# A change to a kernel

A Trainium2 kernel in Tile for eight cores. Each change is traced through the code before it is run; then its result is given, and at the end why.

## The inputs

From the reference program:

~~~python
D_MODEL = 1024
BATCH = 1
SEQ = 512
DEPTH = 1
MEM_LEN = 256
A_HEADS = 8
A_HEAD_DIM = 64
A_WIDTH = A_HEADS * A_HEAD_DIM
MOBA_BLOCK = 256
MOBA_TOPK = 3
Q_BLOCK = 128
G_HEADS = 4
G_WIDTH = D_MODEL - A_WIDTH
G_HEAD_V = G_WIDTH // G_HEADS
G_KEY_WIDTH = G_WIDTH // 2
G_HEAD_K = G_KEY_WIDTH // G_HEADS
G_GATE_RANK = 16
G_GATE_NORM = 16.0
G_CHUNK = 64
MIX_WIDTH = A_WIDTH + G_WIDTH
IN_SPLITS = (A_WIDTH, A_WIDTH, A_WIDTH, G_KEY_WIDTH, G_KEY_WIDTH, G_WIDTH, G_GATE_RANK, G_WIDTH)
IN_COLS = 3 * A_WIDTH + 2 * G_KEY_WIDTH + G_WIDTH + G_GATE_RANK + G_WIDTH
X_HEADS = 4
X_HEAD_DIM = D_MODEL // X_HEADS
D_FF = 4 * D_MODEL
RP_BUCKETS = 32
RP_MAX_DIST = 128
EPS = 1e-6
kernel_name = "hybrid_moba_gla_xattn_block"
_drawn_inputs = setup_float32
def setup_float32(seed: int = 0) -> dict:
    key = jax.random.key(0)
    ks = jax.random.split(key, 20)
    def nrm(k, shape, scale):
        return jax.random.normal(k, shape, jnp.float32) * scale
    def gain(k, shape):
        return 1.0 + 0.05 * jax.random.normal(k, shape, jnp.float32)
    L = DEPTH
    return {
        "x": nrm(ks[0], (BATCH, SEQ, D_MODEL), 1.0),
        "mem": nrm(ks[1], (BATCH, MEM_LEN, D_MODEL), 1.0),
        "rp_table": nrm(ks[2], (RP_BUCKETS, A_HEADS), 0.5),
        "norm_mix": gain(ks[3], (L, D_MODEL)),
        "w_in": nrm(ks[4], (L, D_MODEL, IN_COLS), D_MODEL ** -0.5),
        "w_gate_up": nrm(ks[5], (L, G_GATE_RANK, G_KEY_WIDTH), G_GATE_RANK ** -0.5),
        "b_gate": nrm(ks[6], (L, G_KEY_WIDTH), 0.1),
        "g_norm": gain(ks[7], (L, G_HEAD_V)),
        "w_out": nrm(ks[8], (L, MIX_WIDTH, D_MODEL), MIX_WIDTH ** -0.5),
        "norm_xattn": gain(ks[9], (L, D_MODEL)),
        "norm_mem": gain(ks[10], (L, D_MODEL)),
        "w_xq": nrm(ks[11], (L, D_MODEL, D_MODEL), D_MODEL ** -0.5),
        "w_xkv": nrm(ks[12], (L, D_MODEL, 2 * D_MODEL), D_MODEL ** -0.5),
        "w_xo": nrm(ks[13], (L, D_MODEL, D_MODEL), D_MODEL ** -0.5),
        "norm_mlp": gain(ks[14], (L, D_MODEL)),
        "w_up": nrm(ks[15], (L, D_MODEL, D_FF), D_MODEL ** -0.5),
        "w_down": nrm(ks[16], (L, D_FF, D_MODEL), D_FF ** -0.5),
        "norm_final": gain(ks[17], (D_MODEL,)),
    }
def setup_float32(seed=0):
    import zlib
    import numpy as np
    out = dict(_drawn_inputs(seed))
    spreads = {}
    factors = {'b_gate': 2.946, 'norm_xattn': 8.0, 'norm_mem': 7.622, 'norm_mlp': 6.148}
    for name, (base, spread) in spreads.items():
        noise = np.random.default_rng([zlib.crc32(name.encode()), seed]).standard_normal(out[name].shape)
        drawn = base * np.exp(spread * noise) if base else spread * noise
        out[name] = __import__('jax').numpy.asarray(drawn.astype(out[name].dtype))
    for name, factor in factors.items():
        out[name] = (out[name] * factor).astype(out[name].dtype)
    return out
def setup_inputs():
    return {k: jnp.asarray(v).astype(jnp.bfloat16) for k, v in setup_float32(0).items()}
~~~

## The kernel

This version passes the check below.

~~~python
import numpy as np
import ml_dtypes
from concourse import mybir
import concourse.bass as bass
BF = mybir.dt.bfloat16
HF = mybir.dt.float16
F32 = mybir.dt.float32
ACT = mybir.ActivationFunctionType
ALU = mybir.AluOpType
AX = mybir.AxisListType
ET = mybir.EngineType
GROUPS = [list(range(8))]
EPS = 1e-6
NEG = -30000.0
ORDER = (
    "xT0 ssq0 xT1 ssq1 vps0 ev0 gp xT2 xT3 ev1 ssq2 ssq3 gmix vps1 sC ev3 ev2 r0 C0 gsb rb gcol C1 sB rbc "
    "B0 hankd gxs cC hank sA zp mss mp rcl sV0 mr ab mT B1 A0 sV1 ee l1 mb A1 mn grc kp0 qp0 scan nb3 er "
    "qkg qp1 lg D2 sg mbc E3a E3b qaT E3d kaT grc2 V0 E3c wqT0 KuT dec kvT0 kup wqT1 sp3 kun D1 E1 sp1 v0 "
    "m3 kq1 m1 e1 KdT QiT KQ1 sp2 E2 sp0 m2 e3 V1 QoT V2 v1 KoT QdT kq0 m0 e0 ap0 v2 skq1 n3 up ap1 n1 "
    "KQ0 at0 V3 pT1 e2 skq0 S at1 pT3 v3 og0 n0 og1 PT1 n2 sq0 PT3 pT0 ss0 pT2 sq1 PT0 lnv0 rn0 ss1 oa0 "
    "aTm0 lnv1 ogg1 ogg0 kp1 PT2 aTg0 oa1 kvT1 rn1 aTg1 vo0 aTm1 vo1 VO0 VO1 "
).split()
CHOICE = {'ev0': 'V', 'ev1': 'V', 'sC': 'V', 'ev3': 'V', 'ev2': 'V', 'sB': 'V', 'gxs': 'G', 'sA': 'V', 'rcl': 'G', 'sV0': 'G', 'mT': 'V', 'sV1': 'G', 'grc': 'G', 'D2': 'G', 'grc2': 'G', 'wqT0': 'A', 'wqT1': 'A', 'QiT': 'G', 'QoT': 'V', 'KoT': 'G', 'PT1': 'A', 'PT3': 'V', 'PT0': 'A', 'aTm0': 'A', 'PT2': 'V', 'aTm1': 'A'}
def input_shard_spec():
    all8 = ("core_a", "core_b", "hbm")
    four = ("core_a", "core_b")
    return {
        "mem": (None, "hbm", None),
        "rp_table": (None, all8),
        "w_gate_up": (None, None, four),
        "b_gate": (None, four),
        "g_norm": (None, "hbm"),
        "w_xq": (None, None, four),
        "w_xo": (None, four, None),
        "w_out": (None, None, all8),
        "w_up": (None, None, all8),
        "w_down": (None, all8, None),
    }
def _bucket(d):
    if d < 16:
        return d
    large = 16 + int(np.float32(np.log(np.float32(d) / np.float32(16)) / np.float32(np.log(128 / 16)) * np.float32(16)))
    return min(large, 31)
def _consts():
    bf = ml_dtypes.bfloat16
    ident = np.eye(128)
    pair = np.tile(np.eye(32), (4, 4))
    causal = np.triu(np.ones((128, 128)))
    c = np.concatenate([ident, np.ones((128, 128)), causal, pair, np.fliplr(ident)], axis=1).astype(np.float16)
    e = np.zeros((33, 640))
    for s in range(639):
        d = 638 - s - 127
        if d < 0:
            e[32, s] = NEG
        else:
            e[_bucket(d), s] += 1.0
            e[31, s] -= 1.0
    return c, ident.astype(bf), e.astype(bf)
def kernel(tc, ins, outs):
    nc = tc.nc
    with tc.sbuf_pool(name="sb", bufs=1) as sb, tc.psum_pool(name="ps", bufs=8) as pp:
        with tc.manual_schedule(engines={ET.PE, ET.Activation, ET.DVE, ET.Pool, ET.SP}):
            _body(tc, nc, ins, outs, sb, pp)
def _body(tc, nc, ins, outs, sb, pp):
    out = outs[0]
    cst_np, identb_np, e_np = _consts()
    cst_d = nc.inline_tensor(cst_np, name="cst_tab")
    identb_d = nc.inline_tensor(identb_np, name="identb_tab")
    e_d = nc.inline_tensor(e_np, name="e_tab")
    V, A, P, T, Q = nc.vector, nc.scalar, nc.gpsimd, nc.tensor, nc.sync
    def psf(name, shape=(128, 512)):
        return pp.tile(list(shape), F32, name=name, tag="ps")
    def psb(name, shape=(128, 1024), dt=HF):
        return pp.tile(list(shape), dt, name=name, tag="ps")
    def st(name, shape, dt=BF, tag=None):
        return sb.tile(list(shape), dt, name=name, tag=tag or name)
    x_sb = st("x_sb", (128, 4, 1024))
    identb = st("identb", (128, 128))
    cst = st("cst", (128, 640), HF)
    wC = st("wC", (128, 8, 80))
    wB = st("wB", (128, 8, 2, 64))
    wAV = st("wAV", (128, 8, 5, 64))
    gC = st("gC", (128, 8, 80), HF)
    gB = st("gB", (128, 8, 2, 64), HF)
    gA = st("gA", (128, 8, 2, 64), HF)
    gV = st("gV", (128, 8, 3, 64), HF)
    identh = st("identh", (128, 128), HF)
    rh = st("rh", (128, 4), HF)
    mrh = st("mrh", (128, 1), HF)
    vec = st("vec", (32, 128))
    vmx = st("vmx", (8, 128))
    wgu = st("wgu", (128, 128))
    tab = st("tab", (33, 1))
    esb = st("esb", (33, 640))
    gf = st("gf", (128, 256))
    xs = st("xs", (128, 4, 128))
    mem_sb = st("mem_sb", (128, 1024))
    wxk = st("wxk", (128, 8, 256))
    wxv = st("wxv", (128, 8, 256))
    wxq = st("wxq", (128, 8, 256))
    wxo = st("wxo", (128, 2, 1024))
    wo = st("wo", (128, 8, 128))
    x_r = ins["x"][0].rearrange("(i p) d -> p i d", p=128)
    w_in = ins["w_in"][0]
    zz = st("zz", (128, 512))
    V.memset(zz[:], 0.0)
    V.memset(tab[:], 1.0)
    V.memset(vec[:], 0.0)
    A.dma_start(out=identb[:], in_=identb_d[:, :])
    P.dma_start(out=vmx[:], in_=ins["norm_mix"][0].rearrange("(k p) -> k p", p=128))
    A.preload_act_table_set("natural_log_exp_and_others")
    P.dma_start(out=tab[0:32, :], in_=ins["rp_table"][:, :])
    P.dma_start(out=wgu[64:80, :].rearrange("p (u c) -> p u c", u=2),
                in_=ins["w_gate_up"][0].unsqueeze(1).to_broadcast([16, 2, 64]))
    P.dma_start(out=vec[24:25, :].rearrange("p (u c) -> p u c", u=2),
                in_=ins["b_gate"][:, :].unsqueeze(1).to_broadcast([1, 2, 64]))
    P.dma_start(out=vec[25:26, 0:64], in_=ins["g_norm"][:, :])
    for n, nm in enumerate(["norm_mem", "norm_xattn", "norm_mlp"]):
        P.dma_start(out=vec[8 * n:8 * n + 8, :], in_=ins[nm][0].rearrange("(k p) -> k p", p=128))
    P.dma_start(out=cst[:], in_=cst_d[:, :])
    Q.dma_start(out=x_sb[:, 0, :], in_=x_r[:, 0, :])
    Q.dma_start(out=x_sb[:, 1, :], in_=x_r[:, 1, :])
    Q.dma_start(out=esb[:], in_=e_d[:, :])
    Q.dma_start(out=x_sb[:, 2:4, :], in_=x_r[:, 2:4, :])
    pid = Q.partition_id()
    half_id = pid % 2
    quad = pid // 2
    w_in_k = w_in.rearrange("(k p) c -> p k c", p=128)
    wkv_k = ins["w_xkv"][0].rearrange("(k p) c -> p k c", p=128)
    Q.dma_start(out=wC[:, :, 0:64], in_=w_in_k[:, :, bass.ds(pid * 64 + 2576, 64)])
    Q.dma_start(out=wC[:, :, 64:80], in_=w_in_k[:, :, 2560:2576])
    for u in range(2):
        Q.dma_start(out=wB[:, :, u, :], in_=w_in_k[:, :, bass.ds(quad * 64 + 1536 + 256 * u, 64)])
    Q.dma_start(out=mem_sb[:], in_=ins["mem"][0])
    for u in range(2):
        Q.dma_start(out=wAV[:, :, u, :], in_=w_in_k[:, :, bass.ds(pid * 64 + 512 * u, 64)])
    Q.dma_start(out=wxk[:], in_=wkv_k[:, :, bass.ds(quad * 256, 256)])
    Q.dma_start(out=wAV[:, :, 2, :], in_=w_in_k[:, :, bass.ds(pid * 64 + 1024, 64)])
    Q.dma_start(out=wAV[:, :, 3, :], in_=w_in_k[:, :, bass.ds(pid * 64 + 2048, 64)])
    Q.dma_start(out=wAV[:, :, 4, :], in_=w_in_k[:, :, bass.ds(pid * 64 + (2048 + 64) - half_id * 128, 64)])
    Q.dma_start(out=wxq[:], in_=ins["w_xq"][0].rearrange("(k p) c -> p k c", p=128))
    Q.dma_start(out=wxv[:], in_=wkv_k[:, :, bass.ds(quad * 256 + 1024, 256)])
    Q.dma_start(out=wxo[:], in_=ins["w_xo"][0].rearrange("(k p) c -> p k c", p=128))
    Q.dma_start(out=xs[:], in_=x_r[:, :, bass.ds(pid * 128, 128)])
    Q.dma_start(out=wo[0:64, :, :], in_=ins["w_out"][0][0:512, :].rearrange("(r p) c -> p r c", p=64))
    Q.dma_start(out=wo[64:128, :, :], in_=ins["w_out"][0][512:1024, :].rearrange("(r p) c -> p r c", p=64))
    ident = identh[:]
    P.tensor_copy(identh[:], identb[:])
    ones = cst[:, 128:256]
    causal = cst[:, 256:384]
    pairh = cst[:, 384:512]
    anti = cst[:, 512:640]
    nfill = [0]
    def fill(n, cols=512):
        nfill[0] += 1
        fp = psf(f"fill{nfill[0]}")
        for _ in range(n):
            T.matmul(fp[:, 0:cols], lhsT=zz[:, 0:128], rhs=zz[:, 0:cols], start=True, stop=True)
    eps = st("eps", (128, 1), F32)
    V.memset(eps[:], EPS)
    sgn = st("sgn", (128, 2), F32)
    V.memset(sgn[0:64, 0:1], 1.0 / 16)
    V.memset(sgn[64:128, 0:1], -1.0 / 16)
    V.memset(sgn[0:64, 1:2], 0.125)
    V.memset(sgn[64:128, 1:2], 1.0)
    at = [st(f"at{h}", (128, 256), HF) for h in range(2)]
    for h in range(2):
        V.memset(at[h][:], 0.0)
    nb3 = st("nb3", (128, 4), F32)
    V.memset(nb3[:], 0.0)
    rcl = st("rcl", (64, 512), HF)
    ob = st("ob", (128, 1))
    V.memset(ob[:], 1.0)
    gmix = st("gmix", (128, 8), F32)
    hT = st("hT", (128, 8, 512))
    ssq = st("ssq", (128, 4), F32)
    gcol = st("gcol", (128, 32), F32)
    gmem, gxa, gml = (gcol[:, 8 * n:8 * n + 8] for n in range(3))
    bgate = gcol[:, 24:25]
    gnorm = gcol[0:64, 25:26]
    rbc = st("rbc", (128, 512), F32)
    gsb = st("gsb", (1, 640))
    hank = st("hank", (128, 512))
    cC = st("cC", (80, 512), HF)
    mT = st("mT", (128, 8, 128), HF)
    gxs = st("gxs", (128, 8), F32)
    mbc = st("mbc", (128, 128), F32)
    mss = st("mss", (128, 1), F32)
    kvT = st("kvT", (128, 2, 2, 128), HF)
    wqT = st("wqT", (128, 2, 1024), BF)
    KQ = [st(f"KQ{h}", (128, 4, 128), HF) for h in range(2)]
    VO = [st(f"VO{a}", (128, 2, 2, 128), HF) for a in range(2)]
    aT = [st(f"aT{h}", (128, 256), HF) for h in range(2)]
    PT = st("PT", (128, 4, 512), HF)
    v_sb = st("v_sb", (128, 4, 192), HF)
    qkg = st("qkg", (128, 512), HF)
    qaT = st("qaT", (64, 512), HF)
    kaT = st("kaT", (64, 512), HF)
    ab = st("ab", (128, 512), F32)
    mn = st("mn", (128, 512), F32)
    ee = st("ee", (128, 512), F32)
    l1 = st("l1", (128, 512), F32)
    B = st("B", (128, 512), F32)
    D1 = st("D1", (128, 512), F32, tag="ab")
    D2 = st("D2", (128, 4, 64), F32)
    E1 = st("E1", (128, 512))
    E2 = st("E2", (128, 4, 64), HF)
    E3 = st("E3", (128, 4, 128), HF)
    er = st("er", (64, 512), F32)
    lg = st("lg", (64, 512), F32)
    sg = st("sg", (64, 512), HF)
    grc = st("grc", (64, 512), HF)
    QdT = st("QdT", (64, 512))
    KdT = st("KdT", (64, 512))
    QoT = st("QoT", (64, 4, 64), HF)
    KoT = st("KoT", (64, 4, 64), HF)
    QiT = st("QiT", (64, 3, 128), HF)
    KuT = st("KuT", (64, 3, 128), HF)
    dec = st("dec", (64, 2), F32)
    kun = st("kun", (128, 3, 64), HF)
    S = st("S", (64, 3, 128), HF)
    sq = [st(f"sq{h}", (128, 256), HF) for h in range(2)]
    ogg = [st(f"ogg{h}", (64, 256), F32) for h in range(2)]
    lnv = [st(f"lnv{h}", (64, 256), F32) for h in range(2)]
    rn = [st(f"rn{h}", (64, 256), F32) for h in range(2)]
    Bc = B[:].rearrange("p (c t) -> p c t", c=4)
    B4 = B[:].rearrange("p (c u t) -> p c u t", c=4, u=2)
    B8 = B[:].rearrange("p (s t) -> p s t", s=8)
    g4 = qkg[:].rearrange("p (c u t) -> p c u t", c=4, u=2)
    gc = qkg[:].rearrange("p (c t) -> p c t", c=4)
    pe = [st(f"pe{i}", (128, 128 * (i + 1)), HF) for i in range(4)]
    sm = [st(f"sm{i}", (128, 1), F32) for i in range(4)]
    nm = [st(f"nm{i}", (128, 1), F32) for i in range(4)]
    rc = [st(f"rc{i}", (128, 1), F32) for i in range(4)]
    ps, rr = {}, {}
    ENG = {"A": A, "V": V, "G": P}
    def copy(eng, dst, src_):
        if eng is A:
            A.copy(dst, src_)
        else:
            eng.tensor_copy(dst, src_)
    def rstd_of(s, name, n, scale, half=None):
        ln = st(name + "_ln", (128, n), F32)
        A.activation(ln[:], s, ACT.Ln, bias=eps[:], scale=scale)
        r = st(name + "_r", (128, n), F32)
        if half is not None:
            A.activation(half[:], ln[:], ACT.Exp, scale=-0.5)
        A.activation(r[:], ln[:], ACT.Exp, scale=-0.5)
        return r
    ops = {}
    def op(f, name=None):
        ops[name or f.__name__.strip("_")] = f
        return f
    def mk_x(i):
        def xT(e):
            tp = ps[f"xT{i}"] = psb(f"xT{i}", dt=BF)
            for k in range(8):
                T.transpose(tp[:, 128 * k:128 * k + 128], x_sb[:, i, 128 * k:128 * k + 128], identb[:])
        def ev(e):
            copy(e, hT[:, :, 128 * i:128 * i + 128], ps[f"xT{i}"][:].rearrange("p (k t) -> p k t", k=8))
        def sqx(e):
            junk = sb.tile([128, 1024], BF, name="junk", tag="junk", bufs=2)
            A.activation(junk[:], x_sb[:, i, :], ACT.Square, accum_out=ssq[:, i:i + 1])
        op(xT, f"xT{i}")
        op(ev, f"ev{i}")
        op(sqx, f"ssq{i}")
    for i in range(4):
        mk_x(i)
    @op
    def vps0(e):
        ps["vps0"] = psb("vps0", dt=BF)
        T.transpose(ps["vps0"][:, 0:8], vmx[:], identb[0:8, 0:8])
    op(lambda e: V.tensor_copy(gmix[:], ps["vps0"][:, 0:8]), "gmix")
    @op
    def gp(e):
        ps["gp0"], ps["gp1"] = psf("gp0"), psf("gp1")
        T.matmul(ps["gp0"][0:1, 0:512], lhsT=tab[:], rhs=esb[:, 0:512], start=True, stop=True)
        T.matmul(ps["gp1"][0:1, 0:128], lhsT=tab[:], rhs=esb[:, 512:640], start=True, stop=True)
    @op
    def _gsb(e):
        A.copy(gsb[:, 0:512], ps["gp0"][0:1, :])
        A.copy(gsb[:, 512:640], ps["gp1"][0:1, 0:128])
    @op
    def hankd(e):
        g_ap = gsb[:]
        P.dma_start(out=hank[:], in_=bass.AP(g_ap.tensor, g_ap.offset, [list(g_ap.ap[0]), [1, 128], [1, 512]]))
    op(lambda e: None, "hank")
    @op
    def r0(e):
        rr["r0"] = rstd_of(ssq[:], "x0", 4, 1.0 / 1024, rh)
    def gain(dst, src_, w):
        return lambda e: e.tensor_tensor(dst, src_, gmix[:].unsqueeze(2).to_broadcast([128, 8, w]), ALU.mult)
    op(gain(gC[:], wC[:], 80), "sC")
    op(gain(gB[:].rearrange("p k u c -> p k (u c)"), wB[:].rearrange("p k u c -> p k (u c)"), 128), "sB")
    op(gain(gA[:].rearrange("p k u c -> p k (u c)"), wAV[:, :, 0:2, :].rearrange("p k u c -> p k (u c)"), 128), "sA")
    op(gain(gV[:, :, 0, :], wAV[:, :, 2, :], 64), "sV0")
    op(gain(gV[:, :, 1:3, :].rearrange("p k u c -> p k (u c)"), wAV[:, :, 3:5, :].rearrange("p k u c -> p k (u c)"), 128), "sV1")
    @op
    def vps1(e):
        ps["vps1"] = psb("vps1", dt=BF)
        T.transpose(ps["vps1"][:, 0:32], vec[0:32, :], identb[0:32, 0:32])
    op(lambda e: A.copy(gcol[:], ps["vps1"][:, 0:32]), "gcol")
    def proj_c(hf):
        if hf == 0:
            ps["pC"] = psf("pC")
        for k in range(8):
            T.matmul(ps["pC"][0:80, 256 * hf:256 * hf + 256], lhsT=gC[:, k, :], rhs=hT[:, k, 256 * hf:256 * hf + 256],
                     start=(k == 0), stop=(k == 7))
    op(lambda e: proj_c(0), "C0")
    op(lambda e: proj_c(1), "C1")
    @op
    def rb(e):
        ps["rb"] = psf("rb_ps")
        for i in range(4):
            T.matmul(ps["rb"][:, 128 * i:128 * i + 128], lhsT=rh[:, i:i + 1].to_broadcast([128, 128]), rhs=ident, start=True, stop=True)
    op(lambda e: A.copy(rbc[:], ps["rb"][:]), "rbc")
    op(lambda e: V.tensor_tensor(cC[:], ps["pC"][0:80, :], rbc[0:80, :], ALU.mult), "cC")
    def proj_b(ks):
        if 0 in ks:
            ps["pB"] = psf("pB")
        for k in ks:
            T.matmul(ps["pB"][:], lhsT=gB[:, k, :, :], rhs=hT[:, k, :], start=(k == 0), stop=(k == 7))
    op(lambda e: proj_b(range(4)), "B0")
    op(lambda e: proj_b(range(4, 8)), "B1")
    def proj_a(ks):
        if 0 in ks:
            ps["pA"] = psf("pA")
        for k in ks:
            T.matmul(ps["pA"][:], lhsT=gA[:, k, :, :], rhs=hT[:, k, :], start=(k == 0), stop=(k == 7))
    op(lambda e: proj_a(range(4)), "A0")
    op(lambda e: proj_a(range(4, 8)), "A1")
    def mk_v(i):
        def pv(e):
            if i % 2 == 0:
                ps[f"pV{i // 2}"] = psf(f"pV{i // 2}")
            pV = ps[f"pV{i // 2}"]
            j = i % 2
            for k in range(8):
                T.matmul(pV[:, 256 * j:256 * j + 192], lhsT=hT[:, k, 128 * i:128 * i + 128], rhs=gV[:, k, :, :],
                         start=(k == 0), stop=(k == 7))
        def v(e):
            j = i % 2
            A.activation(v_sb[:, i, :], ps[f"pV{i // 2}"][:, 256 * j:256 * j + 192], ACT.Copy, scale=rr["r0"][:, i:i + 1])
        op(pv, f"V{i}")
        op(v, f"v{i}")
    for i in range(4):
        mk_v(i)
    @op
    def zp(e):
        ps["zp"] = psf("zp")
        T.matmul(ps["zp"][:], lhsT=wgu[64:80, :], rhs=cC[64:80, :], start=True, stop=True)
    op(lambda e: A.activation(ab[:], ps["zp"][:], ACT.Abs, bias=bgate), "ab")
    op(lambda e: V.tensor_scalar(mn[:], ps["zp"][:], bgate, 0.0, op0=ALU.add, op1=ALU.min), "mn")
    op(lambda e: A.activation(ee[:], ab[:], ACT.Exp, scale=-1.0), "ee")
    op(lambda e: A.activation(l1[:], ee[:], ACT.Ln, bias=1.0), "l1")
    op(lambda e: V.scalar_tensor_tensor(qkg[:], ps["pB"][:], sgn[:, 1:2], rbc[:], op0=ALU.mult, op1=ALU.mult), "qkg")
    op(lambda e: V.tensor_tensor_scan(B[:], mn[:], l1[:], 0.0, op0=ALU.add, op1=ALU.subtract), "scan")
    op(lambda e: V.tensor_tensor(D1[:].rearrange("p (s t) -> p s t", s=8), B8, B8[:, :, 31:32].to_broadcast([128, 8, 64]), ALU.subtract), "D1")
    @op
    def _nb3(e):
        V.tensor_scalar(nb3[64:128, :], Bc[64:128, :, 127], 1.0 / 16, None, op0=ALU.mult)
        V.tensor_scalar(nb3[0:64, 1:4], Bc[0:64, 0:3, 127], -1.0 / 16, None, op0=ALU.mult)
    @op
    def _D2(e):
        e.tensor_tensor(D2[0:64], B4[0:64, :, 1, :], B4[0:64, :, 0, 63:64].to_broadcast([64, 4, 64]), ALU.subtract)
        e.tensor_tensor(D2[64:128], B4[64:128, :, 0, :], B4[64:128, :, 0, 63:64].to_broadcast([64, 4, 64]), ALU.subtract)
    op(lambda e: A.activation(E1[:], D1[:], ACT.Exp, scale=sgn[:, 0:1]), "E1")
    op(lambda e: A.activation(E2[:], D2[:], ACT.Exp, scale=sgn[:, 0:1]), "E2")
    for c_ in range(4):
        op(lambda e, c=c_: A.activation(E3[:, c, :], Bc[:, c, :], ACT.Exp, scale=sgn[:, 0:1], bias=nb3[:, c:c + 1]), "E3" + "abcd"[c_])
    op(lambda e: e.tensor_scalar(rcl[:], cC[0:64, :], -40.0, None, op0=ALU.max), "rcl")
    op(lambda e: A.activation(er[:], rcl[:], ACT.Exp, scale=-1.0), "er")
    op(lambda e: e.tensor_scalar(grc[:], rcl[:], gnorm, None, op0=ALU.mult), "grc")
    op(lambda e: A.activation(lg[:], er[:], ACT.Ln, bias=1.0), "lg")
    op(lambda e: A.activation(sg[:], lg[:], ACT.Exp, scale=-1.0), "sg")
    op(lambda e: e.tensor_tensor(grc[:], grc[:], sg[:], ALU.mult), "grc2")
    op(lambda e: V.tensor_tensor(QdT[:], qkg[0:64, :], E1[0:64, :], ALU.mult), "QdT")
    op(lambda e: V.tensor_tensor(KdT[:], qkg[64:128, :], E1[64:128, :], ALU.mult), "KdT")
    op(lambda e: e.tensor_tensor(QoT[:], g4[0:64, :, 1, :], E2[0:64], ALU.mult), "QoT")
    op(lambda e: e.tensor_tensor(KoT[:], g4[64:128, :, 0, :], E2[64:128], ALU.mult), "KoT")
    op(lambda e: e.tensor_tensor(QiT[:], gc[0:64, 1:4, :], E3[0:64, 1:4, :], ALU.mult), "QiT")
    op(lambda e: V.tensor_tensor(KuT[:], gc[64:128, 0:3, :], E3[64:128, 0:3, :], ALU.mult), "KuT")
    op(lambda e: V.tensor_copy(dec[:], E3[0:64, 1:3, 127]), "dec")
    cmask = causal.bitcast(mybir.dt.uint16).unsqueeze(1).to_broadcast([128, 2, 128])
    def mk_a(h):
        def ap(e):
            a_ = ps[f"ap{h}"] = psf(f"ap{h}_")
            for d in range(2):
                cs = slice(128 * (2 * h + d), 128 * (2 * h + d) + 128)
                T.matmul(a_[:, 128 * d:128 * d + 128], lhsT=KdT[:, cs], rhs=QdT[:, cs], start=True, stop=True)
            for d in range(2):
                T.matmul(a_[0:64, 128 * d + 64:128 * d + 128], lhsT=KoT[:, 2 * h + d, :], rhs=QoT[:, 2 * h + d, :], start=True, stop=True)
        op(ap, f"ap{h}")
        op(lambda e: V.copy_predicated(at[h][:].rearrange("p (c t) -> p c t", c=2), cmask,
                                       ps[f"ap{h}"][:, 0:256].rearrange("p (c t) -> p c t", c=2)), f"at{h}")
    mk_a(0)
    mk_a(1)
    @op
    def kup(e):
        ps["kup"] = psb("kup")
        for c in range(3):
            T.transpose(ps["kup"][:, 64 * c:64 * c + 64], KuT[:, c, :], ident[0:64, 0:64])
    op(lambda e: A.copy(kun[:], ps["kup"][:, 0:192].rearrange("p (c d) -> p c d", c=3)), "kun")
    @op
    def up(e):
        ps["up"] = psf("up")
        for c in range(3):
            T.matmul(ps["up"][0:64, 128 * c:128 * c + 128], lhsT=kun[:, c, :], rhs=v_sb[:, c, 64:192], start=True, stop=True)
    @op
    def _S(e):
        V.tensor_copy(S[:, 0, :], ps["up"][0:64, 0:128])
        for c in range(1, 3):
            V.scalar_tensor_tensor(S[:, c, :], S[:, c - 1, :], dec[:, c - 1:c], ps["up"][0:64, 128 * c:128 * c + 128], op0=ALU.mult, op1=ALU.add)
    def mk_g(h):
        def og(e):
            o_ = ps[f"og{h}"] = psf(f"og{h}")
            for d in range(2):
                c = 2 * h + d
                cs = slice(128 * d, 128 * d + 128)
                T.matmul(o_[:, cs], lhsT=v_sb[:, c, 64:192], rhs=at[h][:, cs], start=True, stop=(c == 0))
                if c:
                    T.matmul(o_[:, cs], lhsT=S[:, c - 1, :], rhs=QiT[:, c - 1, :], start=False, stop=True)
        def ss(e):
            ps[f"ss{h}"] = psf(f"ss{h}")
            T.matmul(ps[f"ss{h}"][0:64, 0:256], lhsT=ones[:, 0:64], rhs=sq[h][:], start=True, stop=True)
        op(og, f"og{h}")
        op(lambda e: A.activation(sq[h][:], ps[f"og{h}"][:, 0:256], ACT.Square), f"sq{h}")
        op(ss, f"ss{h}")
        op(lambda e: A.activation(lnv[h][:], ps[f"ss{h}"][0:64, 0:256], ACT.Ln, bias=eps[0:64, :], scale=1.0 / 128), f"lnv{h}")
        op(lambda e: A.activation(rn[h][:], lnv[h][:], ACT.Exp, scale=-0.5), f"rn{h}")
        op(lambda e: V.tensor_tensor(ogg[h][:], ps[f"og{h}"][0:64, 0:256], grc[:, 256 * h:256 * h + 256], ALU.mult), f"ogg{h}")
        op(lambda e: V.tensor_tensor(aT[h][64:128, :], ogg[h][:], rn[h][:], ALU.mult), f"aTg{h}")
    mk_g(0)
    mk_g(1)
    op(lambda e: V.scalar_tensor_tensor(qaT[:], ps["pA"][0:64, :], 0.125, rbc[0:64, :], op0=ALU.mult, op1=ALU.mult), "qaT")
    op(lambda e: V.tensor_tensor(kaT[:], ps["pA"][64:128, :], rbc[64:128, :], ALU.mult), "kaT")
    def mk_m(i):
        n = 128 * (i + 1)
        def sp(e):
            sp_ = ps[f"sp{i}"] = psf(f"sp{i}")
            T.matmul(sp_[:, 0:n], lhsT=qaT[:, 128 * i:128 * i + 128], rhs=kaT[:, 0:n], start=True, stop=False)
            w = min(n, 256)
            T.matmul(sp_[:, n - w:n], lhsT=anti, rhs=hank[:, 512 - w:512], start=False, stop=True)
        def n_(e):
            V.reciprocal(rc[i][:], sm[i][:])
            V.tensor_scalar(pe[i][:], pe[i][:], rc[i][:], None, op0=ALU.mult)
        def pT(e):
            tp = ps[f"pT{i}"] = psb(f"pT{i}")
            for j in range(i + 1):
                T.transpose(tp[:, 128 * j:128 * j + 128], pe[i][:, 128 * j:128 * j + 128], ident)
        op(sp, f"sp{i}")
        op(lambda e: V.tensor_reduce(nm[i][:], ps[f"sp{i}"][:, 0:n], axis=AX.X, op=ALU.max, negate=True), f"m{i}")
        op(lambda e: A.activation(pe[i][:], ps[f"sp{i}"][:, 0:n], ACT.Exp, bias=nm[i][:], accum_out=sm[i][:]), f"e{i}")
        op(n_, f"n{i}")
        op(pT, f"pT{i}")
        op(lambda e: copy(e, PT[:, 0:i + 1, 128 * i:128 * i + 128], ps[f"pT{i}"][:, 0:n].rearrange("p (j q) -> p j q", q=128)), f"PT{i}")
    for i in range(4):
        mk_m(i)
    def mk_o(h):
        def oa(e):
            o_ = ps[f"oa{h}"] = psf(f"oa{h}")
            for d in range(2):
                i = 2 * h + d
                for j in range(i + 1):
                    T.matmul(o_[0:64, 128 * d:128 * d + 128], lhsT=v_sb[:, j, 0:64], rhs=PT[:, j, 128 * i:128 * i + 128],
                             start=(j == 0), stop=(j == i))
        op(oa, f"oa{h}")
        op(lambda e: copy(e, aT[h][0:64, :], ps[f"oa{h}"][0:64, 0:256]), f"aTm{h}")
    mk_o(0)
    mk_o(1)
    @op
    def mp(e):
        ps["mp"] = psb("mp", dt=BF)
        for k in range(8):
            T.transpose(ps["mp"][:, 128 * k:128 * k + 128], mem_sb[:, 128 * k:128 * k + 128], identb[:])
    @op
    def _mT(e):
        if e is A:
            for k in range(8):
                A.activation(mT[:, k, :], ps["mp"][:, 128 * k:128 * k + 128], ACT.Copy, scale=gmem[:, k:k + 1])
        else:
            V.tensor_tensor(mT[:], ps["mp"][:].rearrange("p (k t) -> p k t", k=8), gmem.unsqueeze(2).to_broadcast([128, 8, 128]), ALU.mult)
    @op
    def _mss(e):
        junk = sb.tile([128, 1024], BF, name="junk", tag="junk", bufs=2)
        A.activation(junk[:], mem_sb[:], ACT.Square, accum_out=mss[:])
    @op
    def mr(e):
        rr["mr"] = rstd_of(mss[:], "mr", 1, 1.0 / 1024, mrh)
    op(lambda e: e.tensor_scalar(gxs[:], gxa, 1.0 / 16, None, op0=ALU.mult), "gxs")
    @op
    def mb(e):
        ps["mb"] = psf("mb_ps")
        T.matmul(ps["mb"][:, 0:128], lhsT=mrh[:].to_broadcast([128, 128]), rhs=ident, start=True, stop=True)
    op(lambda e: A.copy(mbc[:], ps["mb"][:, 0:128]), "mbc")
    def mem_kv(w, wt):
        kp = ps[f"kp{w}"] = psf(f"kp{w}")
        for a in range(2):
            for k in range(8):
                T.matmul(kp[:, 128 * a:128 * a + 128], lhsT=wt[:, k, 128 * a:128 * a + 128], rhs=mT[:, k, :],
                         start=(k == 0), stop=(k == 7))
    op(lambda e: mem_kv(0, wxk), "kp0")
    op(lambda e: mem_kv(1, wxv), "kp1")
    op(lambda e: V.tensor_tensor(kvT[:, 0, :, :], ps["kp0"][:, 0:256].rearrange("p (a m) -> p a m", a=2),
                                 mbc[:].unsqueeze(1).to_broadcast([128, 2, 128]), ALU.mult), "kvT0")
    op(lambda e: V.tensor_copy(kvT[:, 1, :, :], ps["kp1"][:, 0:256].rearrange("p (a m) -> p a m", a=2)), "kvT1")
    def mk_q(a):
        def qp(e):
            q_ = ps[f"qp{a}"] = psb(f"qp{a}", dt=BF)
            for k in range(8):
                T.transpose(q_[:, 128 * k:128 * k + 128], wxq[:, k, 128 * a:128 * a + 128], identb[:])
        def kq(e):
            q_ = ps[f"kq{a}"] = psf(f"kq{a}")
            for kk in range(4):
                k = 4 * a + kk
                for b in range(2):
                    T.matmul(q_[:, 128 * kk:128 * kk + 128], lhsT=wqT[:, b, 128 * k:128 * k + 128], rhs=kvT[:, 0, b, :],
                             start=(b == 0), stop=(b == 1))
        def vo(e):
            v_ = ps[f"vo{a}"] = psf(f"vo{a}")
            for b in range(2):
                T.matmul(v_[:], lhsT=kvT[:, 1, b, :], rhs=wxo[:, b, 512 * a:512 * a + 512], start=(b == 0), stop=(b == 1))
        op(qp, f"qp{a}")
        op(lambda e: copy(e, wqT[:, a, :], ps[f"qp{a}"][:]), f"wqT{a}")
        op(kq, f"kq{a}")
        op(lambda e: V.tensor_tensor(KQ[a][:], ps[f"kq{a}"][:].rearrange("p (k m) -> p k m", k=4),
                                     gxs[:, 4 * a:4 * a + 4].unsqueeze(2).to_broadcast([128, 4, 128]), ALU.mult), f"KQ{a}")
        op(vo, f"vo{a}")
        op(lambda e: A.activation(VO[a][:].rearrange("p c q x -> p q c x"),
                                  ps[f"vo{a}"][:].rearrange("p (q c x) -> p q c x", q=2, c=2), ACT.Copy, scale=rr["mr"][:]), f"VO{a}")
    for a in range(2):
        mk_q(a)
    KQa = [st(f"KQa{h}", (128, 4, 8, 128), HF) for h in range(2)]
    VOa = [[st(f"VOa{c}{a}", (128, 8, 2, 128), HF) for a in range(2)] for c in range(2)]
    aall = [st(f"aall{h}", (128, 8, 256), HF) for h in range(2)]
    x1a = [st(f"x1a{h}", (128, 8, 32), HF) for h in range(2)]
    hall = [[st(f"hall{g}{j}", (128, 8, 4, 32), HF) for j in range(2)] for g in range(2)]
    yyr = st("yyr", (128, 2, 2, 8, 4, 32))
    yall = [st(f"yall{g}", (128, 8, 256)) for g in range(2)]
    pairm = st("pairm", (128, 128), F32)
    gmlp = st("gmlp", (128, 2, 4), F32)
    shared = [KQa[0][:], KQa[1][:], aall[0][:], aall[1][:], x1a[0][:], x1a[1][:]]
    shared += [VOa[c][a][:] for c in range(2) for a in range(2)] + [hall[g][j][:] for g in range(2) for j in range(2)]
    shared += [yyr[:], yall[0][:], yall[1][:]]
    wuA_ = st("wuA", (128, 2560), tag="wAV")
    wuA = wuA_[:, 0:2048].rearrange("p (k c) -> p k c", k=4)
    wu_r = ins["w_up"][0].rearrange("(q j p) c -> j p q c", j=2, p=128)
    Q.dma_start(out=wuA, in_=wu_r[0])
    for h in range(4):
        Q.dma_start(out=gf[32 * h:32 * h + 32, :], in_=ins["norm_final"][256 * h:256 * h + 256].partition_broadcast(32))
    nsem = [0]
    def send(cc, dst, src_, **kw):
        sem = cc.sems[nsem[0]]
        nsem[0] += 1
        inc = cc.remote_dma_broadcast_einops(dst, src_, remote_sem=sem, **kw)
        cc.wait_inc(sem, inc, acquire=[dst])
    op(lambda e: send(_cc[0], KQa[0][:], KQ[0][:], repeat="R p k m -> S p k R m"), "skq0")
    op(lambda e: send(_cc[0], KQa[1][:], KQ[1][:], repeat="R p k m -> S p k R m"), "skq1")
    _cc = []
    with tc.collective(replica_groups=GROUPS, shared_outs=shared, sems=25, stream="all") as cc:
        _cc.append(cc)
        fill(6)
        for name in ORDER:
            ops[name](ENG.get(CHOICE.get(name)))
        P.tensor_copy(pairm[:], pairh)
        P.tensor_copy(gmlp[:], gml.rearrange("p (q j) -> p j q", j=2))
        x1T = [st(f"x1T{h}", (128, 8, 32), HF) for h in range(2)]
        p1 = [psf(f"p1{h}") for h in range(2)]
        lo, hi, full = slice(0, 64), slice(64, 128), slice(0, 128)
        def send_vo(cc, c, a, pr=full):
            send(cc, VOa[c][a][pr], VO[a][pr, c, :, :], repeat="R p q x -> S p R q x")
        def out_proj(h):
            for r in range(8):
                T.matmul(p1[h][:, 0:256], lhsT=wo[:, r, :], rhs=aall[h][:, r, :], start=False, stop=(r == 7))
            copy(A if h == 0 else V, x1T[h][:].rearrange("p s t -> p (s t)"), p1[h][:, 0:256])
        send(cc, aall[0][:], aT[0][:], repeat="R p t -> S p R t")
        send(cc, aall[1][:], aT[1][:], repeat="R p t -> S p R t")
        for h in range(2):
            for d in range(2):
                T.matmul(p1[h][:, 128 * d:128 * d + 128], lhsT=xs[:, 2 * h + d, :], rhs=identb[:], start=(d == 0), stop=False)
        send_vo(cc, 0, 0, lo)
        out_proj(0)
        send(cc, x1a[0][:], x1T[0][:], rearrange="R p S t -> S p R t")
        send_vo(cc, 0, 0, hi)
        send_vo(cc, 0, 1, lo)
        out_proj(1)
        send(cc, x1a[1][:], x1T[1][:], rearrange="R p S t -> S p R t")
        send_vo(cc, 0, 1, hi)
        send_vo(cc, 1, 0)
        send_vo(cc, 1, 1)
        def col4(ps_, cols, lhs, rhs, start, stop):
            for q in range(4):
                T.matmul(ps_[32 * q:32 * q + 32, cols], lhsT=lhs(q), rhs=rhs(q), start=start, stop=stop, tile_position=(0, 32 * q))
        c256 = slice(0, 256)
        p2, q1, r1, s1, px, xr, xb, P2, xsum, xrc, P2T, p3 = ({} for _ in range(12))
        x2, t2, h2, rr2 = {}, {}, {}, {}
        def scores(g):
            p2[g] = psf(f"p2_{g}")
            for dt in range(8):
                col4(p2[g], c256, lambda q: x1a[g][:, dt, :], lambda q: KQa[dt // 4][:, dt % 4, 2 * q:2 * q + 2, :], dt == 0, dt == 7)
        def x1_rows(g):
            px[g] = psf(f"px{g}")
            for jj in range(2):
                col4(px[g], slice(128 * jj, 128 * jj + 128), lambda q: x1a[g][:, 2 * q + jj, :], lambda q: ident, True, True)
            jk = sb.tile([128, 256], BF, name="jk", tag="jk", bufs=2)
            s1[g] = st(f"s1{g}", (128, 1), F32)
            A.activation(jk[:], px[g][:, 0:256], ACT.Square, accum_out=s1[g][:])
            xr[g] = st(f"xr{g}", (128, 256), F32)
        def x1_norm(g):
            q1[g] = psf(f"q1{g}")
            T.matmul(q1[g][:, 0:1], lhsT=pairm[:], rhs=s1[g][:], start=True, stop=True)
            r1[g] = rstd_of(q1[g][:, 0:1], f"n1{g}", 1, 1.0 / 1024)
        def row_max(g):
            xm = st(f"xm{g}", (128, 1), F32)
            V.tensor_reduce(xm[:], p2[g][:, 0:256], axis=AX.X, op=ALU.max, negate=True)
            return xm
        def exps(g, xm):
            xb[g] = st(f"xb{g}", (128, 1), F32)
            V.tensor_scalar(xb[g][:], xm[:], r1[g][:], None, op0=ALU.mult)
            P2[g] = st(f"P2{g}", (128, 256), HF)
            xsum[g] = st(f"xsum{g}", (128, 1), F32)
            A.activation(P2[g][:], p2[g][:, 0:256], ACT.Exp, bias=xb[g][:], scale=r1[g][:], accum_out=xsum[g][:])
        def normalise(g):
            xrc[g] = st(f"xrc{g}", (128, 1), F32)
            V.reciprocal(xrc[g][:], xsum[g][:])
            V.tensor_scalar(P2[g][:], P2[g][:], xrc[g][:], None, op0=ALU.mult)
        tp2 = {}
        def probs_T(g):
            tp2[g] = psb(f"tp2{g}")
            for j in range(2):
                T.transpose(tp2[g][:, 128 * j:128 * j + 128], P2[g][:, 128 * j:128 * j + 128], ident)
        def probs_copy(g):
            P2T[g] = st(f"P2T{g}", (128, 2, 4, 32), HF)
            V.tensor_copy(P2T[g][:].rearrange("p j h t -> p (j h t)"), tp2[g][:, 0:256])
        def attn_out(g, c):
            p3[g, c] = psf(f"p3_{g}{c}")
            for r in range(8):
                col4(p3[g, c], slice(0, 128), lambda q: P2T[g][:, r % 2, r // 2, :],
                     lambda q: VOa[c][q // 2][:, r, q % 2, :], r == 0, r == 7)
        def x2_of(g, c):
            if c == 0:
                x2[g] = st(f"x2{g}", (128, 256), HF)
            cs = slice(128 * c, 128 * c + 128)
            V.tensor_tensor(x2[g][:, cs], p3[g, c][:, 0:128], xr[g][:, cs], ALU.add)
        def h2_of(g, c):
            t2[g, c] = psb(f"t2{g}{c}")
            T.transpose(t2[g, c][:, 0:128], x2[g][:, 128 * c:128 * c + 128], ident)
            h2[g, c] = st(f"h2{g}{c}", (128, 4, 32), HF)
            return V.tensor_tensor(h2[g, c][:], t2[g, c][:, 0:128].rearrange("p (q t) -> p q t", q=4),
                                   gmlp[:, c].unsqueeze(2).to_broadcast([128, 4, 32]), ALU.mult)
        x1_rows(0)
        scores(0)
        x1_norm(0)
        xm0 = row_max(0)
        x1_rows(1)
        exps(0, xm0)
        scores(1)
        x1_norm(1)
        normalise(0)
        xm1 = row_max(1)
        A.copy(xr[0][:], px[0][:, 0:256])
        fill(2, 256)
        probs_T(0)
        probs_copy(0)
        exps(1, xm1)
        A.copy(xr[1][:], px[1][:, 0:256])
        attn_out(0, 0)
        x2_of(0, 0)
        normalise(1)
        h2_of(0, 0)
        attn_out(0, 1)
        probs_T(1)
        x2_of(0, 1)
        probs_copy(1)
        h2_last = h2_of(0, 1)
        attn_out(1, 0)
        x2_of(1, 0)
        attn_out(1, 1)
        x2_of(1, 1)
        s2 = st("s2", (128, 2), F32)
        for g in range(2):
            jk = sb.tile([128, 256], BF, name="jk", tag="jk", bufs=2)
            A.activation(jk[:], x2[g][:], ACT.Square, accum_out=s2[:, g:g + 1])
        def mlp_scale():
            q2 = psf("q2")
            T.matmul(q2[:, 0:2], lhsT=pairm[:], rhs=s2[:], start=True, stop=True)
            ms2 = st("ms2", (128, 2), F32)
            V.tensor_scalar(ms2[:], q2[:, 0:2], 1.0 / 1024, EPS, op0=ALU.mult, op1=ALU.add)
            rms = st("rms", (128, 2), F32)
            V.reciprocal(rms[:], ms2[:])
            for g in range(2):
                rr2[g] = rms[:, g:g + 1]
        wuB = st("wuB", (128, 8, 512), tag="KQa1")
        Q.dma_start(out=wuB[:, 0:4, :], in_=wu_r[1])
        wd = st("wd", (128, 4, 1024), tag="KQa0")
        wd_r = ins["w_down"][0].rearrange("(k p) c -> p k c", p=128)
        for f in range(4):
            ld = Q.dma_start(out=wd[:, f, :], in_=wd_r[:, f, :])
            if f == 0:
                tc.add_manual_dep(ld.ins, h2_last.ins.name, mybir.DependencyInfo(mybir.DependencyClass.Sync, mybir.DependencyReason.DATA),
                                  reason="down weights after the first token group has been sent")
        yy = st("yy", (128, 2, 2, 8, 4, 32), tag="x_sb")
        uTs = {}
        def mlp_up(g, fs):
            if 0 in fs:
                uTs[g] = st(f"uT{g}", (128, 4, 256), tag=("mT", "mem_sb")[g])
            uT = uTs[g]
            pu = {f: psf(f"pu{g}{f}") for f in fs}
            for js in (((0,), (1,)) if g == 0 else ((0, 1),)):
                for f in fs:
                    for j in js:
                        for q in range(4):
                            T.matmul(pu[f][:, 0:256], lhsT=(wuA, wuB)[j][:, q, 128 * f:128 * f + 128], rhs=hall[g][j][:, :, q, :],
                                     start=(j == 0 and q == 0), stop=(j == 1 and q == 3))
                    if 1 in js:
                        ru = sb.tile([128, 256], BF, name="ru", tag="ru", bufs=2)
                        A.activation(ru[:], pu[f][:, 0:256], ACT.Relu)
                        V.tensor_tensor(uT[:, f, :], ru[:], ru[:], ALU.mult)
                if g == 0 and 0 in js:
                    h2_of(1, 0)
                    h2_of(1, 1)
        def mlp_down(cc, g, c, mid=None):
            uT = uTs[g]
            for qs in ((0, 1), (2, 3)):
                if mid is not None and qs == (2, 3):
                    mid()
                pd = {q: psf(f"pd{g}{c}{q}") for q in qs}
                for fs in (range(0, 3), range(3, 4)):
                    for q in qs:
                        for f in fs:
                            T.matmul(pd[q][:, 0:256], lhsT=wd[:, f, 256 * q + 128 * c:256 * q + 128 * c + 128], rhs=uT[:, f, :], start=(f == 0), stop=(f == 3))
                for q in qs:
                    copy(V if q % 2 else A, yy[:, g, c, :, q, :], pd[q][:, 0:256].rearrange("p (s t) -> p s t", s=8))
            send(cc, yyr[:, g, c], yy[:, g, c], rearrange="R p S q t -> S p R q t")
        x3, s3, q3, p4 = {}, {}, {}, {}
        red = {}
        def mlp_red(c):
            red[c] = st(f"red{c}", (128, 4, 32))
            with nc.allow_low_precision("the eight bf16 partials are summed in fp32 and rounded once"):
                V.tensor_reduce(red[c][:], yyr[:, 0, c].rearrange("p r q t -> p q t r"), axis=AX.X, op=ALU.add)
        def mlp_x3_all():
            p4[0] = psf("p4_0")
            x3[0] = st("x30", (128, 256), F32)
            s3[0] = st("s30", (128, 1), F32)
            for c in range(2):
                col4(p4[0], slice(128 * c, 128 * c + 128), lambda q: red[c][:, q, :], lambda q: identb[:], True, True)
            V.scalar_tensor_tensor(x3[0][:], p4[0][:, 0:256], rr2[0], x2[0][:], op0=ALU.mult, op1=ALU.add)
            jk = sb.tile([128, 256], BF, name="jk", tag="jk", bufs=2)
            A.activation(jk[:], x3[0][:], ACT.Square, accum_out=s3[0][:])
        def mlp_x3(g, c):
            if c == 0:
                x3[g] = st(f"x3{g}", (128, 256), F32)
                s3[g] = st(f"s3{g}", (128, 2), F32)
                p4[g] = psf(f"p4_{g}")
            cs = slice(128 * c, 128 * c + 128)
            for r in range(8):
                col4(p4[g], cs, lambda q: yyr[:, g, c, r, q, :], lambda q: identb[:], r == 0, r == 7)
            V.scalar_tensor_tensor(x3[g][:, cs], p4[g][:, cs], rr2[g], x2[g][:, cs], op0=ALU.mult, op1=ALU.add)
            jk = sb.tile([128, 256], BF, name="jk", tag="jk", bufs=2)
            A.activation(jk[:, 0:128], x3[g][:, cs], ACT.Square, accum_out=s3[g][:, c:c + 1])
        yo = {}
        def mlp_out(g):
            q3 = psf(f"q3{g}")
            for c in range(g + 1):
                T.matmul(q3[:, 0:1], lhsT=pairm[:], rhs=s3[g][:, c:c + 1], start=(c == 0), stop=(c == g))
            r3 = rstd_of(q3[:, 0:1], f"n3{g}", 1, 1.0 / 1024)
            yo[g] = st(f"yo{g}", (128, 256))
            V.scalar_tensor_tensor(yo[g][:], x3[g][:], r3[:], gf[:], op0=ALU.mult, op1=ALU.mult)
        def send_out(g):
            n = 128 if g == 0 else 32
            for k in range(128 // n):
                send(cc, yall[g][n * k:n * k + n], yo[g][n * k:n * k + n, :], repeat="R p c -> S p R c")
        def store(g):
            o_r = out[0].rearrange("(g r t) (q c) -> g q t r c", g=2, r=8, q=4)
            for q in range(4):
                eng = Q if (q % 2 == 0 or g == 0) else A
                eng.dma_start(out=o_r[g, q], in_=yall[g][32 * q:32 * q + 32, :, :])
        def send_h(g, j):
            send(cc, hall[g][j][:], h2[g, j][:], repeat="R p q t -> S p R q t")
        send_h(0, 0)
        send_h(0, 1)
        mlp_up(0, range(4))
        send_h(1, 0)
        send_h(1, 1)
        mlp_down(cc, 0, 0)
        mlp_scale()
        mlp_down(cc, 0, 1)
        for f in range(4):
            mlp_up(1, (f,))
            if f in (1, 3):
                mlp_red(f // 2)
        mlp_down(cc, 1, 0)
        mlp_x3_all()
        mlp_down(cc, 1, 1, mid=lambda: mlp_out(0))
        send_out(0)
        mlp_x3(1, 0)
        store(0)
        fill(3)
        mlp_x3(1, 1)
        mlp_out(1)
        send_out(1)
        store(1)
~~~

## The check

Each version is built for the chip and then run in the instruction-level simulator with its race detector on. The run must end, and the outputs must be finite and agree with the reference within bounds. A version can fail by a data race, a semaphore race, a deadlock, NaN or inf, wrong values, a read of memory that it has not written, or a refusal by the build. The simulator fills memory that was never written with NaN and refuses most reads of bytes that still belong to an earlier tile. Tile gives a tile its slot at its first write; tiles of one tag take their slots in the order in which the code first writes them, while other ready work may be reordered; a deadlock over slots is found when the kernel is built.

## Change 1, to the kernel above

~~~diff
--- before.py
+++ after.py
@@ -247,6 +247,10 @@
             A.activation(half[:], ln[:], ACT.Exp, scale=-0.5)
         A.activation(r[:], ln[:], ACT.Exp, scale=-0.5)
         return r
+    def rstd_pow(ms, name):
+        r = st(name + "_r", (128, 1), F32)
+        P.tensor_scalar(r[:], ms, EPS, -0.5, op0=ALU.add, op1=ALU.pow)
+        return r
     ops = {}
     def op(f, name=None):
         ops[name or f.__name__.strip("_")] = f
@@ -557,12 +561,12 @@
     op(lambda e: send(_cc[0], KQa[0][:], KQ[0][:], repeat="R p k m -> S p k R m"), "skq0")
     op(lambda e: send(_cc[0], KQa[1][:], KQ[1][:], repeat="R p k m -> S p k R m"), "skq1")
     _cc = []
-    with tc.collective(replica_groups=GROUPS, shared_outs=shared, sems=25, stream="all") as cc:
+    with tc.collective(replica_groups=GROUPS, shared_outs=shared, sems=26, stream="all") as cc:
         _cc.append(cc)
         fill(6)
         for name in ORDER:
             ops[name](ENG.get(CHOICE.get(name)))
-        P.tensor_copy(pairm[:], pairh)
+        P.tensor_scalar(pairm[:], pairh, 1.0 / 1024, None, op0=ALU.mult)
         P.tensor_copy(gmlp[:], gml.rearrange("p (q j) -> p j q", j=2))
         x1T = [st(f"x1T{h}", (128, 8, 32), HF) for h in range(2)]
         p1 = [psf(f"p1{h}") for h in range(2)]
@@ -609,7 +613,7 @@
         def x1_norm(g):
             q1[g] = psf(f"q1{g}")
             T.matmul(q1[g][:, 0:1], lhsT=pairm[:], rhs=s1[g][:], start=True, stop=True)
-            r1[g] = rstd_of(q1[g][:, 0:1], f"n1{g}", 1, 1.0 / 1024)
+            r1[g] = rstd_of(q1[g][:, 0:1], f"n1{g}", 1, 1.0)
         def row_max(g):
             xm = st(f"xm{g}", (128, 1), F32)
             V.tensor_reduce(xm[:], p2[g][:, 0:256], axis=AX.X, op=ALU.max, negate=True)
@@ -685,7 +689,7 @@
             q2 = psf("q2")
             T.matmul(q2[:, 0:2], lhsT=pairm[:], rhs=s2[:], start=True, stop=True)
             ms2 = st("ms2", (128, 2), F32)
-            V.tensor_scalar(ms2[:], q2[:, 0:2], 1.0 / 1024, EPS, op0=ALU.mult, op1=ALU.add)
+            V.tensor_scalar(ms2[:], q2[:, 0:2], EPS, None, op0=ALU.add)
             rms = st("rms", (128, 2), F32)
             V.reciprocal(rms[:], ms2[:])
             for g in range(2):
@@ -763,12 +767,12 @@
             q3 = psf(f"q3{g}")
             for c in range(g + 1):
                 T.matmul(q3[:, 0:1], lhsT=pairm[:], rhs=s3[g][:, c:c + 1], start=(c == 0), stop=(c == g))
-            r3 = rstd_of(q3[:, 0:1], f"n3{g}", 1, 1.0 / 1024)
+            r3 = rstd_pow(q3[:, 0:1], f"n3{g}") if g else rstd_of(q3[:, 0:1], f"n3{g}", 1, 1.0)
             yo[g] = st(f"yo{g}", (128, 256))
             V.scalar_tensor_tensor(yo[g][:], x3[g][:], r3[:], gf[:], op0=ALU.mult, op1=ALU.mult)
-        def send_out(g):
-            n = 128 if g == 0 else 32
-            for k in range(128 // n):
+        def send_out(g, ks):
+            n = 64 if g == 0 else 32
+            for k in ks:
                 send(cc, yall[g][n * k:n * k + n], yo[g][n * k:n * k + n, :], repeat="R p c -> S p R c")
         def store(g):
             o_r = out[0].rearrange("(g r t) (q c) -> g q t r c", g=2, r=8, q=4)
@@ -791,12 +795,15 @@
                 mlp_red(f // 2)
         mlp_down(cc, 1, 0)
         mlp_x3_all()
-        mlp_down(cc, 1, 1, mid=lambda: mlp_out(0))
-        send_out(0)
+        def g0_out():
+            mlp_out(0)
+            send_out(0, (0,))
+        mlp_down(cc, 1, 1, mid=g0_out)
+        send_out(0, (1,))
         mlp_x3(1, 0)
         store(0)
         fill(3)
         mlp_x3(1, 1)
         mlp_out(1)
-        send_out(1)
+        send_out(1, range(4))
         store(1)
~~~

### Trace

1. The diff, hunk by hunk.
- `rstd_pow`: a new helper; an SBUF tile `<name>_r` (128, 1) F32, written by one `P.tensor_scalar` with add `EPS`, then pow -0.5, reading its argument `ms`.
- `sems=25` becomes 26.
- `pairm` is written by `P.tensor_scalar(pairm[:], pairh, 1.0 / 1024, ...)` instead of a copy; same tile, same source.
- `x1_norm`: scale 1.0 / 1024 becomes 1.0.
- `mlp_scale`: the multiply by 1.0 / 1024 is dropped and the add of `EPS` stays.
- `mlp_out`: `rstd_pow(q3[:, 0:1], "n31")` for g = 1; `rstd_of(..., 1.0)` for g = 0. The `q3` tile has tag "ps".
- `send_out(g, ks)`: n is 64 for g = 0 and 32 for g = 1; the caller gives the pieces.
- The tail: `g0_out` runs `mlp_out(0)` and `send_out(0, (0,))` as `mid`; `send_out(0, (1,))` follows; `send_out(1, range(4))`.

2. Semaphore count. `send` takes `cc.sems[nsem[0]]` and adds one. In trace order: `skq0`, `skq1` give 2; the two `aall` sends give 4; `send_vo` is called for (0,0,lo), (0,0,hi), (0,1,lo), (0,1,hi), (1,0), (1,1), giving 10; two `x1a` sends give 12; four `send_h` give 16; four `mlp_down` sends give 20. Before the change, `send_out(0)` made one (21) and `send_out(1)` four (25). Now `send_out(0, ...)` makes two and `send_out(1, ...)` four: 26, indices 0 to 25. `sems=26` covers the last index, 25. Every transfer still has its own semaphore, so no increment of one transfer can meet another's wait.

3. Do the split sends cover `yall[0]`? With n = 64, k = 0 sends rows 0:64 and k = 1 sends rows 64:128. `store(0)` comes after both and reads `yall[0][32 * q:32 * q + 32]` for q = 0..3, which lies in 0:128. Each piece names its destination in `acquire=[dst]`, so the stores have the two waits in front of them in the trace. For g = 1, `range(4)` with n = 32 gives rows 0:128 as before. Row coverage is complete.

4. Is `yo[0]` written before the earlier send? `g0_out` calls `mlp_out(0)` first, whose last line writes all 128 rows of `yo[0]`. `x3[0]` and `s3[0]` come from `mlp_x3_all()`, called before this `mlp_down`. The first piece now takes its semaphore before the last `yyr` send; all cores run the same trace, so both ends use the same index. This ordering holds.

5. The scale of `pairm`. `pairh = cst[:, 384:512]` is an fp16 SBUF slice holding 0 and 1. The result is 0 or 2^-10, exact in F32, and both operands are in SBUF, where GpSimd may read and write. Readers are the matmuls of `x1_norm`, `mlp_scale` and `mlp_out`. For a row sum s, each PSUM value is now s / 1024 instead of s. `x1_norm` takes Ln with scale 1.0 and bias `eps`: ln(s/1024 + EPS), the same as before. `mlp_scale` adds `EPS` and takes the reciprocal: the same. `mlp_out(0)` with scale 1.0: the same. All three users were adjusted together and no fourth matmul uses `pairm`, so values agree.

6. The new helper's value. For g = 1, `q3` accumulates over c = 0, 1 (`start=(c == 0), stop=(c == g)`), giving the mean square; (mean + EPS)^-0.5 is the wanted factor. The arithmetic is right as a formula. Whether pow is precise or offered on GpSimd, the Trainium skill does not say. The tile `n31_r` is a new name in place of the old `n31_r` from `rstd_of`, and `n31_ln` is gone, so there is no space growth.

7. Operand legality of the same line. Which engine and which memory does it use? `V, A, P, T, Q = nc.vector, nc.scalar, nc.gpsimd, ...` makes `P` GpSimd. The call is `rstd_pow(q3[:, 0:1], f"n3{g}")`, and `q3 = psf(f"q3{g}")` is `pp.tile(..., tag="ps")`, from `tc.psum_pool(name="ps", bufs=8)`. So `ms` is a PSUM access pattern, and `P.tensor_scalar(r[:], ms, EPS, -0.5, ...)` has a GpSimd instruction read PSUM directly.

8. Could an intermediate copy or a choice of engine rescue it? The helper has no copy into SBUF, and the engine is named as `P`, not left to the scheduler. The Trainium skill's PSUM page states that GpSimd cannot touch PSUM at all and that any GpSimd operation with a PSUM operand fails the compiler's verifier ("GPSIMD Instructions cannot access PSUM"). The path is reached: `mlp_out(1)` is called unconditionally in the tail with g = 1, so the truthy branch of the conditional runs on every build. The finding follows: an illegal operand, independent of schedule or data.

9. Does the earlier code already do such a read on Pool? The `CHOICE` entries with 'G' (`gxs`, `sV0`, `sV1`, `rcl`, `grc`, `grc2`, `D2`, `QiT`, `KoT`) read `gcol`, `wAV`, `gmix`, `cC`, `rcl`, `grc`, `sg`, `B`, `qkg`, `E3`, `E2`: all SBUF. `pairm` and `gmlp` also read SBUF. The new line is the only Pool instruction with a PSUM input.

10. Ranking. Sends, semaphores and scaling come out consistent. The one fault is the GpSimd read of `q3` in PSUM, certain on every schedule and met at build time before any simulation. The forecast is a refusal by the build on that operand; a small chance remains that the builder used here does not enforce it.

Verdict before the run: the build refuses it (chance of passing: 3 in 100).

### Result

The version was refused by the build.

~~~text
AssertionError: tensor_scalar on nc.gpsimd: op0=add and op1=pow must each be one of bypass, add, subtract, mult, max, min, is_equal, is_gt, is_ge, is_le, is_lt, the Pool engine's TENSOR_SCALAR op set (neuron-cc: NCC_IXCG966 "Instruction engine check failed (Pool)"; a bit-vector op pair is a Vector-engine-only form there, NCC_IBIR766). not_equal and the bit-vector ops run on nc.vector.tensor_scalar; divide, pow, mod and abs_max on neither engine's tensor_scalar
~~~

## Trying a fix

The message refuses `op0=add` with `op1=pow` on `nc.gpsimd`: `pow` is outside the Pool set. Only one printed line asks for it, `P.tensor_scalar(r[:], ms, EPS, -0.5, op0=ALU.add, op1=ALU.pow)` in `rstd_pow`, which the changed `r3` line of `mlp_out` calls for g = 1 with `q3[:, 0:1]`. Step 6 left the op open; steps 7 and 8 found another fault in that line, `ms` being a PSUM tile, which the message does not name. A repair can supply (mean + EPS)^-0.5 from an engine that reads PSUM, without `pow`. Moving the line to `V` fails, since the message excludes `pow` there too, and copying `q3` to SBUF leaves the op illegal. `rstd_of` with scale 1.0, as used for g = 0, cures both and keeps the scaled `pairm`.

~~~diff
--- before.py
+++ after.py
@@ -247,8 +247,4 @@
             A.activation(half[:], ln[:], ACT.Exp, scale=-0.5)
         A.activation(r[:], ln[:], ACT.Exp, scale=-0.5)
-        return r
-    def rstd_pow(ms, name):
-        r = st(name + "_r", (128, 1), F32)
-        P.tensor_scalar(r[:], ms, EPS, -0.5, op0=ALU.add, op1=ALU.pow)
         return r
     ops = {}
@@ -768,5 +764,5 @@
             for c in range(g + 1):
                 T.matmul(q3[:, 0:1], lhsT=pairm[:], rhs=s3[g][:, c:c + 1], start=(c == 0), stop=(c == g))
-            r3 = rstd_pow(q3[:, 0:1], f"n3{g}") if g else rstd_of(q3[:, 0:1], f"n3{g}", 1, 1.0)
+            r3 = rstd_of(q3[:, 0:1], f"n3{g}", 1, 1.0)
             yo[g] = st(f"yo{g}", (128, 256))
             V.scalar_tensor_tensor(yo[g][:], x3[g][:], r3[:], gf[:], op0=ALU.mult, op1=ALU.mult)
~~~

Both groups now take Ln and Exp on ScalarE, which may read the PSUM tile, and no `pow` or Pool read of PSUM remains. With `pairm` holding 1/1024, scale 1.0 gives the earlier value. `n31_ln` returns, as in the passing kernel. The count stays 26 for 26 sends. What remains unproved is the split `yo[0]` transfer, whose first half now precedes a `yyr` send, and whether one more semaphore fits; both look sound. Chance of passing: 88 in 100.

The patched version passed the check.

The run confirms that the build accepts the version without `rstd_pow` and that its values agree, with the 26 semaphores and the split `yo[0]` transfer in place; it was not run on a chip. The patch cures the fault: the instruction is gone, and no check is loosened. It gives up the change's single Pool instruction for the g = 1 factor. The PSUM read left with `pow`, so no run tested it alone.

## Why change 1 failed

The deciding rule comes from the message: both ops of a Pool `tensor_scalar` must be in the set it lists, and pow is in neither engine's. Before the change `mlp_out` used `rstd_of` for both groups, whose Ln and Exp run on ScalarE, an engine that reads PSUM. The other new Pool line, on `pairm`, uses `ALU.mult`, which is allowed. The refused build yields no program, so nothing reaches a chip.

The trace in hindsight. The forecast of a refusal was right, but the outcome was reached by another cause: steps 7 and 8 blamed the PSUM operand of the right instruction, while the message reports its op. How the build would treat that operand alone was not run. Step 6 came nearest, and left pow open; the result settles that doubt.

Step 10 is false: "The one fault is the GpSimd read of `q3` in PSUM". There are two, and the build reported the other. Step 6 is also false in "a new name in place of the old `n31_r`": `name + "_r"` gives the same name in both versions.

The semaphore count recounts to 26, indices 0 to 25. Step 2 is false in "In trace order": `ORDER` runs `skq1` before `skq0`, the `x1a` sends fall between the `send_vo` calls, and the first `send_out(0, ...)` now comes before the last `mlp_down` send; the total does not depend on this.

To carry over. When a change adds a `tensor_scalar` on the Pool engine, check each ALU op against that engine's allowed set as well as the memory of each operand; pow is allowed on neither the Pool nor the Vector engine's `tensor_scalar`.
